# A change to a kernel

A Trainium2 kernel in raw Bass. Each change is traced through the code before it is run; then its result is given, and at the end why.

## The inputs

From the reference program:

~~~python
D_MODEL = 1024
BATCH = 1
SEQ = 128
DEPTH = 2
DEC_BATCH = 1
DEC_SEQ = 256
PAST_LEN = 128
GRID_W = 64
N_MIXERS = 2
N_HYENA_LAYERS = (DEPTH + 1) // 2
N_ATTN_LAYERS = DEPTH // 2
SHORT_CONV = 3
FILTER_HIDDEN = 64
N_BANDS = 16
POS_EMB_DIM = 1 + 2 * N_BANDS
DECAY_TARGET = 1e-2
FAST_DECAY_PCT = 0.3
SLOW_DECAY_PCT = 1.5
N_HEADS = 16
HEAD_DIM = D_MODEL // N_HEADS
WIN_ROWS = 8
WIN_COLS = 16
Q_BLOCK = 128
N_GROUPS = 4
EXPERTS_PER_GROUP = 4
N_EXPERTS = N_GROUPS * EXPERTS_PER_GROUP
TOP_K = 2
D_EXPERT = 512
DEEPNORM_ALPHA = (2 * DEPTH) ** 0.25
DEEPNORM_BETA = (8 * DEPTH) ** -0.25
LN_EPS = 1e-5
kernel_name = 'hybrid_hyena_natten_hmoe_diffusion_step'
~~~

The reference program's inputs, by name, type and shape:

~~~text
x_prompt: float32 [1, 128, 1024]
x_sample: float32 [1, 256, 1024]
cache_k: float32 [1, 1, 16, 128, 64]
cache_v: float32 [1, 1, 16, 128, 64]
c: float32 [1, 1024]
c_ctx: float32 [1024]
w_ada: float32 [2, 1024, 6144]
b_ada: float32 [2, 6144]
ln_g: float32 [2, 2, 1024]
ln_b: float32 [2, 2, 1024]
hy_w_in: float32 [1, 1024, 3072]
hy_b_in: float32 [1, 3072]
hy_conv_w: float32 [1, 3, 3072]
hy_conv_b: float32 [1, 3072]
hy_f_w1: float32 [1, 33, 64]
hy_f_b1: float32 [1, 64]
hy_f_w2: float32 [1, 64, 64]
hy_f_b2: float32 [1, 64]
hy_f_w3: float32 [1, 64, 2048]
hy_f_freq: float32 [1, 64]
hy_decay: float32 [1, 2048]
hy_d: float32 [1, 1024]
hy_w_out: float32 [1, 1024, 1024]
hy_b_out: float32 [1, 1024]
na_w_qkv: float32 [1, 1024, 3072]
na_b_qkv: float32 [1, 3072]
na_rpb: float32 [1, 16, 15, 31]
na_w_out: float32 [1, 1024, 1024]
na_b_out: float32 [1, 1024]
moe_w_group: float32 [2, 1024, 4]
moe_b_group: float32 [2, 4]
moe_w_expert: float32 [2, 1024, 16]
moe_b_expert: float32 [2, 16]
moe_w_up: float32 [2, 16, 1024, 1024]
moe_w_down: float32 [2, 16, 512, 1024]
~~~

## The kernel

This version passes the check below. Parts that the changes do not touch are left out, as marked.

~~~python
import math
from contextlib import ExitStack
import numpy as np
import concourse.bass as bass
from concourse import mybir
D = 1024
KT = D // 128
PROMPT, SAMPLE = 128, 256
TOK = PROMPT + SAMPLE
TT = TOK // 128
COND = [0, 1, 1]
DEPTH = 2
# ... lines 13 to 15 left out
PAIRS = HEADS // 2
EXPERTS, GROUPS, PER_GROUP = 16, 4, 4
FE = 512
SLOT_TOK = 32
MAX_NB = TOK // SLOT_TOK
MAX_BLOCKS = 2 * TOK // SLOT_TOK + EXPERTS
FH, FEAT = 64, 33
ALPHA = (2 * DEPTH) ** 0.25
# ... lines 24 to 26 left out
TILE_AT = [1, PROMPT + 2, PROMPT + 2 + 128]
NEG = -1.0e30
RING = 6
# ... lines 30 to 53 stand in the diff
            W_COUNT.append(loads[slot])
            W_PREV.append(last.get(slot))
            last[slot] = len(W_SLOT) - 1
place_weights()
def ending(l):
    return [(f"out{l}_00", 1), (f"out{l}_01", 1), (f"out{l}_10", 1), (f"xf{l}_0", 2), (f"out{l}_11", 1), (f"logit{l}_0", 1), (f"tok{l}_0", 2),
            (f"out{l}_20", 1), (f"xf{l}_1", 2), (f"out{l}_21", 1), (f"logit{l}_1", 1), (f"tok{l}_1", 2),
            (f"gf{l}", 1), (f"xf{l}_2", 2), (f"logit{l}_2", 1), (f"tok{l}_2", 2), (f"rank{l}", 1)]
G_AT = {}
_at = 0
# ... lines 64 to 73 stand in the diff
    shift = 0
    for first, fixed, bank in (("out0_00", "xf0_2", 4), ("xm1_0", "xm1_0", 0), ("out1_00", "xf1_2", 4)):
        if g >= G_AT[first]:
            shift = bank - G_AT[fixed] % 8
    return (g + shift) % 8
def ada_row(n):
    return 0 if n == 0 else 2 * n - 1
def ada_col(n, count):
# ... lines 82 to 85 left out
V_COLS = 312
MLP_W1, MLP_W2, MLP_COL = TOK, TOK + FH, TOK + 3 * FH
MLP_COLS = MLP_COL + 3
# ... lines 89 to 93 left out
def shape_constants():
# ... lines 95 to 101 left out
    cp, sp = tables(PROMPT)
# ... lines 103 to 124 left out
def side_by_side(A, feat, cols):
    vectors = np.concatenate([A[n].reshape(-1, 128) for n in ("b_ada", "c_ctx", "c")]
                             + [A["na_b_qkv"][0, 0:2 * D].reshape(-1, 128)]
                             + [A[n].reshape(-1, 128) for n in ("hy_b_in", "hy_conv_w", "hy_conv_b", "ln_g", "ln_b")])
    first = np.concatenate([vectors.T, np.eye(128, dtype=np.float32), cols], axis=1)
    mlp = np.zeros((128, MLP_COLS), np.float32)
    mlp[:FEAT, 0:TOK] = feat
    mlp[:FEAT, MLP_W1:MLP_W1 + FH] = A["hy_f_w1"][0]
    for half in range(2):
# ... lines 134 to 140 stand in the diff
    band = (col[None] >= start[:, None]) & (col[None] < start[:, None] + WIN_COLS)
    row = np.arange(ROWS)
    dr = row[None] - row[:, None] + WIN_ROWS - 1
    dc = np.clip(col[None] - col[:, None], 1 - WIN_COLS, WIN_COLS - 1) + WIN_COLS - 1
    table = np.concatenate([rpb.reshape(HEADS, -1), np.full((HEADS, 1), NEG, np.float32)], axis=1)
    where = dr[:, None, :, None] * (2 * WIN_COLS - 1) + dc[None, :, None, :]
    where = np.where(band[None, :, None, :], where, table.shape[1] - 1).reshape(2, 128, SAMPLE)
    laid = table[:, where].reshape(PAIRS, 2, 2, 128, SAMPLE).transpose(2, 0, 3, 1, 4)
    return np.ascontiguousarray(laid.reshape(2 * PAIRS, 128, 2, SAMPLE))
def build(nc, A, y_prompt, y_sample, new_k, new_v):
# ... lines 151 to 153 left out
    AX = mybir.AxisListType.X
    ctx = ExitStack()
    with ctx:
        origin = (nc.sbuf_base + 31) // 32 * 32
        def at(name, shape, offset, dt=f32):
            return nc.alloc_sbuf_tensor_at(name, shape, dt, offset=origin + offset)
        RA = RING * 16384
        RX0 = RA + 12288 + 12384
        RTOK = RX0 + 12384
        RK = RTOK + 12288
        RM = RK + 24576
        RS = RM + 15872
        ring = [at(f"ring{r}", [128, 4096], r * 16384) for r in range(RING)]
# ... lines 167 to 173 left out
        mlp = at("mlp", [128, MLP_COLS], RA)
# ... lines 175 to 195 left out
        rows = at("rows", [128, 3, D], RK)
# ... lines 197 to 202 left out
        P = at("P", [128, 3, 2, 384], RM + 4096)
# ... lines 204 to 245 left out
        gate = at("gate", [128, 2, D], o)
# ... lines 247 to 249 left out
        first = at("first", [128, V_COLS + 136], o); o += 4 * V_COLS + 544
        VT, ident, cols = first[:, 0:V_COLS], first[:, V_COLS:V_COLS + 128], first[:, V_COLS + 128:V_COLS + 136]
        mod = [at(f"mod{l}", [128, 48, 2], o + 384 * l) for l in range(2)]; o += 768
# ... lines 253 to 258 left out
        credit = at("credit", [128, 8], o); o += 32
        fold = at("fold", [128, 8, 2], o - 32 - 192)
        assert origin + o <= nc.sbuf_usable_end, (origin + o, nc.sbuf_usable_end)
        ps = [ctx.enter_context(nc.psum_tensor(f"bank{i}", [128, 512], f32)) for i in range(8)]
        def sem(name):
            return ctx.enter_context(nc.semaphore(name))
        w_loaded = [sem(f"w_loaded{r}") for r in range(RING + EXTRA)]
        expert_done = [sem(f"expert_done{l}") for l in range(DEPTH)]
        group_ready = sem("group_ready")
        evacuated = [sem(f"evacuated{b}") for b in range(8)]
        first_in, x_in, filt_in, rows_in, rows_moe_in, moe_in, att_in, dft_in = (
# ... lines 270 to 275 stand in the diff
        tmp_ready, Y_moved = sem("tmp_ready"), sem("Y_moved")
        ftmp_ready, hsum_ready = sem("ftmp_ready"), sem("hsum_ready")
        dabs_ready, guards_ready, z_ready, z_used, u_ready, Y_ready = (
            sem(n) for n in ("dabs_ready", "guards_ready", "z_ready", "z_used", "u_ready", "Y_ready"))
        var_ready, sd_ready, mean_ready, norm_done, ln_done, dve_step = (
            sem(n) for n in ("var_ready", "sd_ready", "mean_ready", "norm_done", "ln_done", "dve_step"))
        ex_ready, ex_done, M_ready, nb_ready, idx_ready = (
            sem(n) for n in ("ex_ready", "ex_done", "M_ready", "nb_ready", "idx_ready"))
        s_ready, max_ready, p_ready, rden_ready, t_ready, pv_done, o_evac, bias_in, pad_ready = (
            sem(n) for n in ("s_ready", "max_ready", "p_ready", "rden_ready", "t_ready", "pv_done", "o_evac",
                             "bias_in", "pad_ready"))
        pt_ready = [sem(f"pt_ready{i}") for i in range(2)]
        scaled = [sem(f"scaled{i}") for i in range(2)]
        bias_in = [sem(f"bias_in{i}") for i in range(3)]
        kv_out = sem("kv_out")
        spread_ready, spread_evac, wk_ready, acc_ready, eye_ready, affine_half, pool_ln, eps_ready = (
            sem(n) for n in ("spread_ready", "spread_evac", "wk_ready", "acc_ready", "eye_ready", "affine_half", "pool_ln", "eps_ready"))
        y_out = sem("y_out")
        slots_cleared = [sem(f"slots_cleared{l}") for l in range(DEPTH)]
        slots = [nc.dram_tensor(f"slots{l}", [(MAX_BLOCKS + 4) * SLOT_TOK, D], f32).ap() for l in range(DEPTH)]
        moe_sems = []
        for l in range(DEPTH):
            moe_sems.append({n: sem(f"{n}{l}") for n in (
# ... lines 299 to 303 left out
        def acc_spans(t):
            if t < 2:
                return [(acc_at(t, o), slice(256 * o, 256 * o + 256)) for o in range(4)]
# ... lines 307 to 312 stand in the diff
            eng.wait_ge(group_ready, g + 1)
        def wait_evacuated(eng, g):
            eng.wait_ge(evacuated[g % 8], g // 8 + 1)
        def wait_all_evacuated(eng, end):
            for g in range(end - 8, end):
                wait_evacuated(eng, g)
        @block.sync
        def _(sp):
            def last_group(j):
                for seg, _, _, count in COND_SEG:
                    if 0 <= j - W_AT[seg] < count:
                        return G_AT[seg] + ada_row(j - W_AT[seg])
                for l in range(DEPTH):
                    if 0 <= j - W_AT[f"out{l}"] < OUT_W:
                        return G_AT[f"out{l}_2{j - W_AT[f'out{l}']}"]
# ... lines 328 to 335 stand in the diff
                    return
                for l in range(DEPTH):
                    m = W_AT[f"moe{l}"]
# ... lines 339 to 344 stand in the diff
                sp.dma_start(w_view(i, k, 4096 // k), src.rearrange("(k p) n -> p k n", p=128)
                             ).then_inc(w_loaded[W_SLOT[i]], 16)
            def load_biases():
                sp.wait_ge(ln_done, TT * 2)
                for m in range(2 * PAIRS):
                    if m >= 3:
                        sp.wait_ge(max_ready, 2 * (PAIRS + m - 2))
                    sp.dma_start(bm[:, m % 3, :, 0:SAMPLE], A["na_bias"][m]).then_inc(bias_in[m % 3], 16)
            def experts(l):
                up, down = A["moe_w_up"][l], A["moe_w_down"][l]
                first = W_AT[f"moe{l}"]
                def piece(i, src):
                    sp.dma_start(w_view(i, 4, 1024), src.rearrange("o (k p) n -> p (o k) n", p=128)
                                 ).then_inc(w_loaded[W_SLOT[i]], 16)
                S = moe_sems[l]
                for i in range(MOE_W):
# ... lines 361 to 363 left out
                    if i < RING:
                        wait_slot_free(first + i)
                    elif i == RING:
                        sp.wait_ge(group_ready, G_AT[f"tok{l}_2"] + 2)
                        sp.wait_ge(ln_done, TT * (2 * l + 1))
                    elif i == RING + 3:
                        sp.wait_ge(S["slots_filled"], 96)
                        sp.wait_ge(S["gathered"], 3)
                    elif i == RING + 4:
                        sp.wait_ge(S["x_added"], 1)
                    elif i >= RING + EXTRA:
                        sp.wait_ge(expert_done[l], (i - RING - EXTRA) // 3 + 1)
                    piece(first + i, up[e:e + 1, c * 512:(c + 1) * 512, :] if c < 2 else down[e:e + 1, :, :])
            def rows_after_experts(l):
                sp.wait_ge(expert_done[l], EXPERTS - 1)
                for src, r in ((A["ln_g"][l, 1], 1), (A["ln_b"][l, 1], 2)):
                    sp.dma_start(rows_moe[:, r, :], bass.AP(src.tensor, src.offset, [[0, 128], [1, D]])).then_inc(rows_moe_in, 16)
            def cond(k):
# ... lines 382 to 387 stand in the diff
            for d in range(2):
                sp.dma_start(fw3[d * FH:(d + 1) * FH, :], A["hy_f_w3"][0][:, d * D:(d + 1) * D]).then_inc(filt_in, 16)
            cond(0)
            cond(1)
# ... lines 392 to 412 stand in the diff
            rows_after_experts(1)
            for t in (1, 2, 0):
                if t == 0:
                    sp.wait_ge(pool_ln, 1)
                else:
                    sp.wait_ge(ln_done, 3 * TT + t)
                dst = y_prompt[0] if t == 0 else y_sample[0, (t - 1) * 128:t * 128, :]
                sp.dma_start(dst, x[:, t, :]).then_inc(y_out, 16)
            sp.wait_ge(y_out, 48)
        @block.gpsimd
        def _(pool):
# ... lines 424 to 434 left out
            def clear_slots(l):
                pool.dma_start(slots[l].rearrange("(a p) d -> p a d", p=SLOT_TOK),
                               A["k_zero"].unsqueeze(1).to_broadcast([SLOT_TOK, MAX_BLOCKS + 4, D])).then_inc(slots_cleared[l], 16)
            pool.wait_ge(group_ready, G_AT["in_1"] + 4)
# ... lines 439 to 446 left out
            def load_rows(l, bias):
                row_to_all(rows[:, 0, :], bias, D).then_inc(rows_in, 16)
# ... lines 449 to 505 left out
        def _(pe):
# ... lines 507 to 512 left out
            def cond(name, l, n0, count):
                for n in range(count + 1):
                    if n < count:
                        i = W_AT[name] + n
                        out = bank(G_AT[name] + ada_row(n))
                        wait_weights(pe, i)
                        w = w_view(i, 8, 512)
                        for k in range(KT):
                            q = slice(32 * (k % 4), 32 * (k % 4) + 32)
                            last = mm(out[q, :], scond[:, k, :], w[:, k, :], k < 4, k >= 4)
                        last.then_inc(group_ready, 1)
                    if n >= 1:
                        out = bank(G_AT[name] + ada_col(n - 1, count))
                        wait_evacuated(pe, G_AT[name] + ada_row(n - 1))
                        for f in range(4):
                            last = mm(out[:, 2 * f:2 * f + 2],
                                      arow_at[l][:, (n0 + n - 1) % 2, f * 128:(f + 1) * 128], cond_sum[:])
                        last.then_inc(group_ready, 1)
            def gates(name, l, first_col, conds=(0, 1)):
                for c in conds:
                    for h in range(2):
                        g = G_AT[name] + 2 * (c - conds[0]) + h
                        out = bank(g)
                        for j in range(4):
                            col = mod[l][:, first_col + 4 * h + j, c:c + 1]
                            last = mm(out[:, j * 128:(j + 1) * 128], col.to_broadcast([128, 128]), ident[:])
                        last.then_inc(group_ready, 1)
# ... lines 540 to 593 left out
            wait_all_evacuated(pe, G_AT["xm0"] + KT)
            for s in range(IN_W):
# ... lines 596 to 598 left out
                for f in range(4):
                    out = bank(G_AT[f"in_{s}"] + f)
                    for k in range(KT):
                        last = mm(out[:, 0:TOK], w[:, k, f * 128:(f + 1) * 128], hT0[:, k, :], k == 0, k == KT - 1)
                    last.then_inc(group_ready, 1)
                if s == 0:
                    pe.wait_ge(dft_in, 32)
                    for q in range(3):
# ... lines 607 to 613 stand in the diff
            for n in range(6):
# ... lines 615 to 621 stand in the diff
                out = bank(G_AT["inv"] + j)
                js = slice(j * 128, (j + 1) * 128)
                mm(out[:, 0:128], Y[:, 0, 0, js], Cpi, True, False)
# ... lines 625 to 631 left out
            pe.wait_ge(mod_ready, 2)
            gates("gm0", 0, 16)
            wait_all_evacuated(pe, G_AT["out0_00"])
            def project_out(l, src):
# ... lines 636 to 643 left out
                def turn(t):
# ... lines 645 to 650 left out
                def logits(t):
                    out = bank(G_AT[f"logit{l}_{t}"])
                    for h in range(2):
                        wait_evacuated(pe, G_AT[f"xf{l}_{t}"] + h)
# ... lines 655 to 683 left out
            def moe(l):
# ... lines 685 to 713 left out
                first = W_AT[f"moe{l}"]
# ... lines 715 to 794 left out
            project_out(0, yT)
            moe(0)
            pe.wait_ge(norm_done, 2 * TT + 2)
# ... lines 798 to 812 stand in the diff
                    out = bank(G_AT["qk"] + 4 * s + f)
                    for k in range(KT):
# ... lines 815 to 821 stand in the diff
                    out = bank(G_AT["v"] + TT * h + t)
                    for k in range(KT):
                        last = mm(out[:, :], hT[:, k, t * 128:(t + 1) * 128], w[:, k, :], k == 0, k == KT - 1)
                    last.then_inc(group_ready, 1)
            for h in range(2):
                out = bank(G_AT["kctx"] + h)
# ... lines 828 to 833 stand in the diff
            def scores(u):
                t, j = divmod(u, PAIRS)
                if u >= 2:
# ... lines 837 to 885 left out
        def _(act):
            act.wait_ge(first_in, 16)
            act.wait_ge(scond_zero, 1)
            nc.scalar.activation(scond[:, :, 0:2].rearrange("p k c -> p c k"),
                                 VT[:, V_CC:V_CC + 16].rearrange("p (c k) -> p c k", c=2), ACT.Silu).then_inc(scond_ready, 1)
            def cond(name, l, n0, count):
                for n in range(count + 1):
                    if n < count:
                        g = G_AT[name] + ada_row(n)
                        wait_group(act, g)
                        nc.scalar.activation(arow_at[l][:, (n0 + n) % 2, :], ps[bank_of(g)][:, :], ACT.Copy
                                             ).then_inc(evacuated[g % 8], 1)
                    if n >= 1:
                        g = G_AT[name] + ada_col(n - 1, count)
                        f = 4 * (n0 + n - 1)
                        wait_group(act, g)
                        nc.scalar.activation(mod[l][:, f:f + 4, :].rearrange("p f c -> p (f c)"), ps[bank_of(g)][:, 0:8],
                                             ACT.Copy).then_inc(evacuated[g % 8], 1)
# ... lines 904 to 910 left out
            nc.scalar.activation(mh2[:], marg[:], ACT.Sin).then_inc(mh_ready, 1)
            decays(1)
            cond(*COND_SEG[0])
# ... lines 914 to 919 stand in the diff
                    wait_group(act, g)
                    nc.scalar.activation(K[:, q, 1, h * 512:(h + 1) * 512], ps[bank_of(g)][:, :], ACT.Copy).then_inc(evacuated[g % 8], 1)
            def modulate_odd(name, l, shift, scale, dst=hT):
                for j in range(1, KT, 2):
                    g = G_AT[name] + j
                    wait_group(act, g)
                    for c, (a, b) in enumerate(((0, PROMPT), (PROMPT, TOK))):
                        last = nc.scalar.activation(dst[:, j, a:b], ps[bank_of(g)][:, a:b], ACT.Identity,
                                                    bias=mod[l][:, shift + j, c:c + 1], scale=mod[l][:, scale + j, c:c + 1])
                    last.then_inc(evacuated[g % 8], 1)
            act.wait_ge(mod_ready, 1)
# ... lines 931 to 934 left out
            for n in range(24):
# ... lines 936 to 939 left out
                for a, b, at_ in SEQ_AT:
                    last = nc.scalar.activation(zt[:, n % 2, at_:at_ + b - a], ps[bank_of(g)][:, a:b], ACT.Identity,
                                                bias=VT[:, V_BIN + n:V_BIN + n + 1])
                last.then_inc(evacuated[g % 8], 1)
                if n == 3:
# ... lines 945 to 952 stand in the diff
                g = G_AT["ut"] + n
# ... lines 954 to 960 stand in the diff
                nc.scalar.activation(sd[:, 0, t:t + 1], mv[:, t, 1:2], ACT.Sqrt, bias=credit[:, 7:8]).then_inc(sd_ready, 1)
                act.wait_ge(mean_ready, TT * n + t + 1)
                if n % 2 == 1 and t == 0:
                    act.wait_ge(var_ready, TT * n + 2)
                spans = [(x[:, t, hs], hs) for hs in (slice(0, 512), slice(512, 1024))] if n % 2 == 0 else acc_spans(t)
                for i, (src, cs) in enumerate(spans):
                    ins = nc.scalar.activation(x[:, t, cs], src, ACT.Identity, bias=sd[:, 2, t:t + 1], scale=sd[:, 0, t:t + 1])
                    if len(spans) == 2 or i % 2 == 1:
                        ins.then_inc(norm_done, 1)
            def modulate_upper(name, l, shift, scale, t):
# ... lines 971 to 976 left out
                last.then_inc(evacuated[g % 8], 1)
            def rows_of(l, t):
                for h in range(2):
                    g = G_AT[f"tok{l}_{t}"] + h
                    wait_group(act, g)
                    nc.scalar.activation(tok[:, t, :].rearrange("a (j m p) -> a m j p", j=4, m=KT)[:, 4 * h:4 * h + 4, :, :],
                                         ps[bank_of(g)][:, :].rearrange("a (m j p) -> a m j p", m=4, j=4), ACT.Copy
                                         ).then_inc(evacuated[g % 8], 1)
            def moe(l):
# ... lines 986 to 995 left out
                nc.scalar.activation(gate_s[:].rearrange("p c n -> p (c n)"), ps[bank_of(g)][:, :], ACT.Copy).then_inc(evacuated[g % 8], 1)
# ... lines 997 to 1009 left out
                def load_rows(n, b):
                    act.wait_ge(S["xgT_ready"], n - 1)
                    for j in range(4):
                        act.dma_start(group_row[b][32 * j:32 * j + 32, :],
                                      slots[l][bass.ds(n * SLOT_TOK, SLOT_TOK), 256 * j:256 * j + 256]).then_inc(S[f"rows{b}_in"], 16)
                def gated(g):
                    act.wait_ge(S["up_ready"], g + 1)
                    nc.scalar.activation(sa[:], ps[0][:, 0:128], ACT.Silu).then_inc(S["sa_ready"], 1)
# ... lines 1018 to 1043 left out
                if l == 0:
                    modulate_upper("xm1_0", 1, 0, 8, 0)
                normalize(2 * l + 1, 2)
                if l == 0:
                    modulate_upper("xm1_1", 1, 0, 8, 1)
                    modulate_upper("xm1_2", 1, 0, 8, 2)
# ... lines 1050 to 1055 stand in the diff
                nc.scalar.activation(kT[:, j, :], ps[bank_of(g)][:, 0:TOK], ACT.Identity,
                                     bias=VT[:, V_BQK + KT + j:V_BQK + KT + j + 1]).then_inc(evacuated[g % 8], 1)
            for g in (G_AT["v"], G_AT["v"] + TT):
# ... lines 1059 to 1061 left out
            for h in range(2):
                g = G_AT["kctx"] + h
                wait_group(act, g)
                nc.scalar.activation(kst[:, h * 512:(h + 1) * 512], ps[bank_of(g)][:, :], ACT.Copy).then_inc(evacuated[g % 8], 1)
            for h in range(2):
                wait_evacuated(act, G_AT["kctx"] + h)
# ... lines 1068 to 1070 left out
            def exponentials(u):
                for i in range(2):
                    m = slice(2 * u + i, 2 * u + i + 1)
                    act.wait_ge(max_ready, 2 * u + i + 1)
                    if u < PAIRS:
                        if u >= 3 and i == 0:
                            act.wait_ge(t_ready, u - 2)
                        ins = nc.scalar.activation(P[:, u % 3, i, 0:128], ps[2 * (u % 2) + i][:, 0:128], ACT.Exp,
                                                   bias=nmax[:, m], accum_out=den[:, m])
                    else:
                        ins = nc.scalar.activation(P[:, u % 3, i, :], P[:, u % 3, i, :], ACT.Exp, bias=nmax[:, m],
                                                   scale=-1.0, accum_out=den[:, m])
                    ins.then_inc(p_ready, 1)
# ... lines 1084 to 1088 left out
                nc.scalar.activation(PT[:, u % 2, 0, 0:n], ps[4][:, 0:n], ACT.Copy).then_inc(pt_ready[0], 1)
            for n in range(units + 2):
                if n < units:
# ... lines 1092 to 1097 stand in the diff
        def _(dve):
            v = nc.vector
            steps = [0]
            def link(ins):
                steps[0] += 1
                ins.then_inc(dve_step, 1)
                dve.wait_ge(dve_step, steps[0])
            v.memset(scond[:], 0.0).then_inc(scond_zero, 1)
            v.memset(credit[:, 7:8], LN_EPS).then_inc(eps_ready, 1)
            dve.wait_ge(first_in, 16)
# ... lines 1108 to 1115 stand in the diff
                for a in (8, 32):
                    if first <= a < to:
                        link(v.tensor_scalar_add(mod[l][:, a:a + 8, :], mod[l][:, a:a + 8, :], 1.0))
                        if (l, a) != (0, 8):
                            norm = 8 * (2 * l if a == 32 else 2 * l - 1)
                            ln_g, ln_b = (VT[:, at_ + norm:at_ + norm + 8].unsqueeze(2).to_broadcast([128, 8, 2]) for at_ in (V_LNG, V_LNB))
# ... lines 1122 to 1127 stand in the diff
            c2 = float(np.round((two_pi - c1) * 2 ** 20) / 2 ** 20)
            c3 = float(np.float32(two_pi - c1 - c2))
            magic = float(1.5 * 2 ** 23)
            for n in range(2):
                g = G_AT[f"mlp{n}"]
# ... lines 1133 to 1135 left out
                v.tensor_scalar(arg, ps[bank_of(g)][p, 0:TOK], fcol[p, n:n + 1], fcol[p, 2:3], ALU.add, ALU.mult
                                ).then_inc(evacuated[g % 8], 1)
# ... lines 1138 to 1147 left out
            for t in range(TT):
                dve.wait_ge(decay_ready, t + 1)
                for h in range(2):
# ... lines 1151 to 1155 left out
                    for d in range(2):
                        wait_group(dve, g + d)
                        v.tensor_tensor(ftmp[n % 2][:, d, :], ps[bank_of(g + d)][:, :],
                                        decay[:, t, d * D + h * 512:d * D + (h + 1) * 512], ALU.mult
                                        ).then_inc(evacuated[(g + d) % 8], 1)
                    wait_evacuated(dve, g)
                    wait_evacuated(dve, g + 1)
                    v.memset(credit[:, 0:2], 0.0).then_inc(ftmp_ready, 2)
# ... lines 1164 to 1176 left out
            def gates(name):
                for n in range(4):
                    g = G_AT[name] + n
                    wait_group(dve, g)
                    v.tensor_copy(gate[:, n // 2, (n % 2) * 512:(n % 2 + 1) * 512], ps[bank_of(g)][:, :]).then_inc(evacuated[g % 8], 1)
            def modulate_even(name, l, shift, scale, dst=hT):
                for j in range(0, KT, 2):
# ... lines 1184 to 1188 left out
                    last.then_inc(evacuated[g % 8], 1)
            dve.wait_ge(mod_ready, 1)
# ... lines 1191 to 1193 left out
            for n in range(24):
# ... lines 1195 to 1198 left out
                W = PAD - 2
# ... lines 1200 to 1204 left out
                v.scalar_tensor_tensor(out=dst, in0=z[:, 2:2 + W], scalar=tap[2], in1=a[:, 1:1 + W],
                                       op0=ALU.mult, op1=ALU.add).then_inc(z_used, 1)
# ... lines 1207 to 1211 left out
                if part == 2:
                    ins = v.tensor_tensor(uT[:, j, 1:1 + W], uT[:, j, 1:1 + W], a[:, 1:1 + W], ALU.mult)
                    if j == KT - 1:
# ... lines 1215 to 1220 stand in the diff
                gc = G_AT[f"dft{n}"]
                wait_group(dve, gc)
                wait_group(dve, gc + 1)
# ... lines 1224 to 1226 left out
                link(v.tensor_tensor(Y[:, q, 0, hs], uc[:, :], K[:, q, 0, hs], ALU.mult))
                v.tensor_tensor(ytmp[n % 2][:, 0, :], us[:, :], K[:, q, 1, hs], ALU.mult).then_inc(tmp_ready, 1)
                v.tensor_tensor(Y[:, q, 1, hs], uc[:, :], K[:, q, 1, hs], ALU.mult).then_inc(evacuated[gc % 8], 1)
                dve.wait_ge(evacuated[gc % 8], gc // 8 + 1)
                v.tensor_tensor(ytmp[n % 2][:, 1, :], us[:, :], K[:, q, 0, hs], ALU.mult).then_inc(evacuated[(gc + 1) % 8], 1)
                wait_evacuated(dve, gc + 1)
                if h == 0:
                    v.memset(credit[:, 5:6], 0.0).then_inc(tmp_ready, 1)
                    v.tensor_tensor(Y[:, q, 1, hs], Y[:, q, 1, hs], ytmp[n % 2][:, 1, :], ALU.add).then_inc(Y_ready, 1)
# ... lines 1236 to 1243 stand in the diff
                g = G_AT["inv"] + j
                wait_group(dve, g)
                for a, b, at_ in SEQ_AT:
# ... lines 1247 to 1257 stand in the diff
            def center(n, t):
                dve.wait_ge(sd_ready, TT * n + t + 1)
                link(v.reciprocal(sd[:, 0, t:t + 1], sd[:, 0, t:t + 1]))
                v.tensor_scalar(sd[:, 2, t:t + 1], mv[:, t, 0:1], sd[:, 0, t:t + 1], -1.0, ALU.mult, ALU.mult
                                ).then_inc(mean_ready, 1)
            def affine_g(t, r):
                link(v.tensor_tensor(x[:, t, :], x[:, t, :], r[:, 1, :], ALU.mult))
            def affine_b(t, r):
                v.tensor_tensor(x[:, t, :], x[:, t, :], r[:, 2, :], ALU.add).then_inc(ln_done, 1)
            def modulate_lower(name, l, shift, scale, t):
# ... lines 1268 to 1273 left out
                last.then_inc(evacuated[g % 8], 1)
            def add_logits(l, t):
# ... lines 1276 to 1278 left out
                ins = v.tensor_tensor(Lg[:, t, :], ps[bank_of(g)][:, 0:20], br[:], ALU.add)
                ins.then_inc(evacuated[g % 8], 1)
                dve.wait_ge(evacuated[g % 8], g // 8 + 1)
# ... lines 1282 to 1320 left out
            def moe(l):
# ... lines 1322 to 1397 left out
                def group(g, rows_sem, count, src):
                    dve.wait_ge(S["sa_ready"], g + 1)
                    v.tensor_tensor(he[:], sa[:], ps[0][:, 128:256], ALU.mult).then_inc(S["he_ready"], 1)
                    dve.wait_ge(S["he_ready"], g + 1)
                    v.transpose(heT[:], he[:]).then_inc(S["heT_ready"], 1)
                    dve.wait_ge(rows_sem, count)
                    turned(src[:])
                    dve.wait_ge(S["srow_ready"], g + 1)
                    v.scalar_tensor_tensor(out=ohk[:], in0=pos_all[:, 0, :], scalar=srow[:], in1=wk_all[:, 0, :],
                                           op0=ALU.is_equal, op1=ALU.mult).then_inc(S["ohk_ready"], 1)
                    dve.wait_ge(S["combined"], g * 2 + 2)
                    v.scalar_tensor_tensor(out=ohT[:].rearrange("p t n -> p (t n)"), in0=pos_all[:, 1, :], scalar=srow[:],
                                           in1=wk_all[:, 1, :], op0=ALU.is_equal, op1=ALU.mult).then_inc(S["ohk_ready"], 1)
# ... lines 1411 to 1422 left out
                for t in range(TT):
                    spans = acc_spans(t)
                    for i, (src, _) in enumerate(spans):
# ... lines 1426 to 1428 left out
                        center(2 * l + 1, t - 1)
                center(2 * l + 1, 2)
            residual(0)
# ... lines 1432 to 1442 stand in the diff
                affine_g(t, rows_moe)
                affine_b(t, rows_moe)
            for j in range(KT):
                g = G_AT["qk"] + j
# ... lines 1447 to 1452 stand in the diff
                h, t = divmod(n, TT)
# ... lines 1454 to 1459 stand in the diff
                for i in range(2):
                    S, m = ps[2 * (u % 2) + i], nmax[:, 2 * u + i:2 * u + i + 1]
                    if u < PAIRS:
                        ins = v.reduce_max(m, S[:, 0:PROMPT], AX, negate=True)
                    else:
# ... lines 1465 to 1468 left out
                        ins = v.tensor_tensor_reduce(P[:, u % 3, i, :], S[:, 0:384], bm[:, (u - PAIRS) % 3, i, :], -1.0, 3.0e38,
                                                     ALU.add, ALU.min, m)
                    ins.then_inc(max_ready, 1)
# ... lines 1472 to 1530 left out
~~~

## The check

Each version is built for the chip and then run in the instruction-level simulator with its race detector on. The run must end, and the outputs must be finite and agree with the reference within bounds. A version can fail by a data race, a semaphore race, a deadlock, NaN or inf, wrong values, a read of memory that it has not written, or a refusal by the build. The simulator fills memory that was never written with NaN and refuses most reads of bytes that still belong to an earlier tile. The race detector takes semaphore waits and drains, with what follows from them, as order. Queue order serves between TensorE's matmuls and transposes, except in the row-tile case below; on another engine it does not order a compute instruction's write after an earlier compute instruction's read, whatever the distance. It also counts as data races, when nothing orders them, two engines on one PSUM bank and 32-partition quadrant, reads included; two matmuls from different row tiles of one tiling mode into one bank and quadrant; and two Pool instructions in which different Q7 cores both read or both write the same 16 partitions, the cores being counted from each operand's start partition. A wait on an engine's compute instruction covers its earlier compute instructions. Most reads of SBUF or PSUM bytes last written under another tensor's name are refused, padding included.

## Change 1, to the kernel above

~~~diff
--- before.py
+++ after.py
@@ -30,24 +30,33 @@
 EXTRA = 5
 ADA_W, IN_W, OUT_W, QKV_W = 12, 6, 2, 6
 MOE_W = 3 * EXPERTS
-COND_SEG = [("cond0", 0, 0, 1), ("cond1", 0, 1, 1), ("cond2", 0, 2, 2),
-            ("cond3", 0, 4, 3), ("cond4", 0, 7, 3), ("cond5", 0, 10, 2), ("cond6", 1, 0, 3), ("cond7", 1, 3, 3), ("cond8", 1, 6, 3),
-            ("cond9", 1, 9, 1), ("cond10", 1, 10, 1), ("cond11", 1, 11, 1)]
+COND_SEG = [("cond0", 0, 0, 1), ("cond1", 0, 1, 1), ("cond2", 0, 2, 2), ("cond3", 0, 11, 1),
+            ("cond4", 1, 0, 1), ("cond5", 1, 1, 1), ("cond6", 1, 2, 1), ("cond7", 1, 3, 1)]
+DOTS = [[4, 5, 6, 7, 8, 9, 10], [4, 5, 6, 7, 8, 9, 10, 11]]
+DOT_ROWS = [4 * len(pieces) for pieces in DOTS]
+LOAD_ORDER = ["cond0", "cond1", "cond2", "in_0", "sb0", "dot0_4", "in_1", "dot0_5", "dot0_6", "in_2", "dot0_7", "in_3", "dot0_8",
+              "in_4", "dot0_9", "cond3", "in_5", "dot0_10", "cond4", "cond5", "cond6", "cond7", "out0", "moe0",
+              "sb1", "qkv_0", "dot1_4", "dot1_5", "qkv_1", "dot1_6", "dot1_7", "qkv_2", "dot1_8", "dot1_9", "qkv_3", "dot1_10", "dot1_11",
+              "qkv_4", "qkv_5", "out1", "moe1"]
+LAST_DOTS = [f"dot{l}_{DOTS[l][-1]}" for l in range(DEPTH)]
+PIECES = {"cond2": 2, "out0": OUT_W, "out1": OUT_W, "moe0": MOE_W, "moe1": MOE_W}
 W_AT, W_SLOT, W_COUNT, W_PREV = {}, [], [], []
 def place_weights():
-    turn, last, loads = list(range(RING)), {}, {}
-    at = 0
-    for name, n in ([("cond0", 1), ("cond1", 1), ("cond2", 2)]
-                    + [p for s in range(IN_W) for p in ((f"in_{s}", 1), (f"cond{3 + s}", COND_SEG[3 + s][3]))]
-                    + [("cond9", 1), ("cond10", 1), ("cond11", 1), ("out0", OUT_W), ("moe0", MOE_W), ("qkv", QKV_W), ("out1", OUT_W), ("moe1", MOE_W)]):
+    free, held, last, loads = list(range(RING)), [], {}, {}
+    for name in LOAD_ORDER:
+        n = PIECES.get(name, 1)
         W_AT[name] = len(W_SLOT)
         if name.startswith("moe"):
-            turn = turn[at % RING:] + turn[:at % RING] + [RING + s for s in range(EXTRA)]
+            turn = free + [RING + s for s in range(EXTRA)]
             slots = [turn[s % len(turn)] for s in range(MOE_W)]
-            turn, at = [s for s in slots[-len(turn):] if s < RING], 0
+            free = [s for s in slots[-len(turn):] if s < RING]
         else:
-            slots = [turn[(at + s) % RING] for s in range(n)]
-            at += n
+            slots = []
+            for _ in range(n):
+                slots.append(free.pop(0))
+                (held if name.startswith("sb") else free).append(slots[-1])
+            if name in LAST_DOTS:
+                free.append(held.pop())
         for slot in slots:
             loads[slot] = loads.get(slot, 0) + 1
             W_SLOT.append(slot)
@@ -64,10 +73,10 @@
 for _name, _n in [("mlp0", 1), ("mlp1", 1), ("filt0", 4), ("cond0", 2), ("filt1", 4), ("cond1", 2), ("filt2", 4), ("cond2", 4),
                   ("xm0", 8),
                   *[p for s in range(IN_W) for p in ((f"in_{s}", 4), *([(f"filtK{q}", 4) for q in range(3)] if s == 0 else []),
-                                                     (f"cond{3 + s}", 2 * COND_SEG[3 + s][3]))],
-                  ("ut", 6), ("dft0", 2), ("dft1", 2), ("cond9", 2), ("dft2", 2), ("dft3", 2), ("cond10", 2),
-                  ("dft4", 2), ("dft5", 2), ("cond11", 2), ("inv", 8), ("gm0", 4), *ending(0),
-                  ("xm1_0", 2), ("xm1_1", 2), ("gm1a", 2), ("xm1_2", 2), ("gm1b", 2), ("qk", 16), ("v", 6), ("kctx", 2), *ending(1)]:
+                                                     *([(f"cond{s - 1}", 2)] if s >= 4 else []))],
+                  ("ut", 6), ("dft0", 2), ("dft1", 2), ("cond5", 2), ("dft2", 2), ("dft3", 2), ("cond6", 2),
+                  ("dft4", 2), ("dft5", 2), ("cond7", 2), ("inv", 8), ("gm0", 4), *ending(0),
+                  ("xm1_0", 2), ("xm1_1", 2), ("xm1_2", 2), ("qk", 16), ("v", 6), ("kctx", 2), ("gm1a", 2), ("gm1b", 2), *ending(1)]:
     G_AT[_name] = _at
     _at += _n
 def bank_of(g):
@@ -134,7 +143,9 @@
         mlp[0:FH, MLP_W2 + half * FH:MLP_W2 + (half + 1) * FH] = A["hy_f_w2"][0]
     for i, n in enumerate(("hy_f_b1", "hy_f_b2", "hy_f_freq")):
         mlp[:, MLP_COL + i] = np.tile(A[n][0], 2)
-    return {"k_first": np.ascontiguousarray(first, np.float32), "k_mlp": mlp}
+    rows = {f"k_ada{l}": np.ascontiguousarray(A["w_ada"][l][:, 512 * DOTS[l][0]:512 * DOTS[l][-1] + 512].T) for l in range(DEPTH)}
+    conds = np.concatenate([A["c_ctx"].reshape(-1), A["c"].reshape(-1)])
+    return {"k_first": np.ascontiguousarray(first, np.float32), "k_mlp": mlp, "k_cond": np.ascontiguousarray(conds, np.float32), **rows}
 def neighbour_bias(rpb):
     col = np.arange(GRID_W)
     start = np.clip(col - WIN_COLS // 2, 0, GRID_W - WIN_COLS)
@@ -270,6 +281,7 @@
             sem(n) for n in ("first_in", "x_in", "filt_in", "rows_in", "rows_moe_in", "moe_in", "att_in", "dft_in"))
         scond_ready, mod_ready, scond_zero = sem("scond_ready"), sem("mod_ready"), sem("scond_zero")
         cond_sum_ready = sem("cond_sum_ready")
+        sb_ready, dot_done = sem("sb_ready"), sem("dot_done")
         marg_ready, mh_ready, decay_ready, taps_ready = (
             sem(n) for n in ("marg_ready", "mh_ready", "decay_ready", "taps_ready"))
         mlp_in, dabs_in, hdif_ready = sem("mlp_in"), sem("dabs_in"), sem("hdif_ready")
@@ -307,6 +319,8 @@
             return [(ps[6 + h][:, :], slice(512 * h, 512 * h + 512)) for h in range(2)]
         def w_view(i, k, n):
             return ring[W_SLOT[i]][:, :].rearrange("p (k n) -> p k n", k=k)
+        def cond_rows(l):
+            return ring[W_SLOT[W_AT[f"sb{l}"]]]
         def wait_weights(eng, i):
             eng.wait_ge(w_loaded[W_SLOT[i]], 16 * W_COUNT[i])
         def wait_group(eng, g):
@@ -328,8 +342,9 @@
                 for s in range(IN_W):
                     if j == W_AT[f"in_{s}"]:
                         return G_AT[f"in_{s}"] + 3
-                s = j - W_AT["qkv"]
-                return G_AT["qk"] + 4 * s + 3 if s < 4 else G_AT["v"] + TT * (s - 4) + TT - 1
+                for s in range(QKV_W):
+                    if j == W_AT[f"qkv_{s}"]:
+                        return G_AT["qk"] + 4 * s + 3 if s < 4 else G_AT["v"] + TT * (s - 4) + TT - 1
             def wait_slot_free(i):
                 j = W_PREV[i]
                 if j is None:
@@ -339,6 +354,13 @@
                     if m <= j < m + MOE_W:
                         sp.wait_ge(expert_done[l], (j - m) // 3 + 1)
                         return
+                    if j == W_AT[f"sb{l}"]:
+                        sp.wait_ge(dot_done, len(DOTS[0]) + l * len(DOTS[1]))
+                        return
+                    for r, n in enumerate(DOTS[l]):
+                        if j == W_AT[f"dot{l}_{n}"]:
+                            sp.wait_ge(dot_done, l * len(DOTS[0]) + r + 1)
+                            return
                 sp.wait_ge(group_ready, last_group(j) + 1)
             def load(i, src, k):
                 wait_slot_free(i)
@@ -382,6 +404,23 @@
                 seg, l, n0, count = COND_SEG[k]
                 for n in range(count):
                     load(W_AT[seg] + n, A["w_ada"][l][:, (n0 + n) * 512:(n0 + n + 1) * 512], 8)
+            def load_named(name):
+                kind, _, n = name.partition("_")
+                if name.startswith("cond"):
+                    cond(int(name[4:]))
+                elif kind == "in":
+                    load(W_AT[name], A["hy_w_in"][0][:, int(n) * 512:(int(n) + 1) * 512], 8)
+                elif kind == "qkv":
+                    load(W_AT[name], A["na_w_qkv"][0][:, int(n) * 512:(int(n) + 1) * 512], 8)
+                elif kind.startswith("dot"):
+                    l = int(kind[3:])
+                    r = 512 * (int(n) - DOTS[l][0])
+                    load(W_AT[name], A[f"k_ada{l}"][r:r + 512, :], 4)
+                else:
+                    i = W_AT[name]
+                    wait_slot_free(i)
+                    sp.dma_start(ring[W_SLOT[i]][:, 0:2 * D], bass.AP(A["k_cond"].tensor, A["k_cond"].offset, [[0, 128], [1, 2 * D]])
+                                 ).then_inc(w_loaded[W_SLOT[i]], 16)
             sp.dma_start(first[:], A["k_first"]).then_inc(first_in, 16)
             sp.dma_start(mlp[:], A["k_mlp"]).then_inc(mlp_in, 16)
             sp.dma_start(dabs[:], bass.AP(A["hy_decay"].tensor, A["hy_decay"].offset, [[0, 128], [1, 2 * D]])).then_inc(dabs_in, 16)
@@ -392,21 +431,18 @@
             cond(2)
             sp.dma_start(x[:, 0, :], A["x_prompt"][0]).then_inc(x_in, 16)
             sp.dma_start(x[:, 1:3, :], A["x_sample"][0].rearrange("(t p) d -> p t d", p=128)).then_inc(x_in, 16)
-            for s in range(IN_W):
-                load(W_AT[f"in_{s}"], A["hy_w_in"][0][:, s * 512:(s + 1) * 512], 8)
-                if s == 0:
+            for name in LOAD_ORDER[LOAD_ORDER.index("in_0"):LOAD_ORDER.index("out0")]:
+                load_named(name)
+                if name == "in_0":
                     sp.dma_start(dft[:], A["k_dft"]).then_inc(dft_in, 16)
                     sp.dma_start(skip[:], bass.AP(A["hy_d"].tensor, A["hy_d"].offset, [[0, 128], [1, D]])).then_inc(dft_in, 16)
-                cond(3 + s)
-            for k in (9, 10, 11):
-                cond(k)
             for s in range(OUT_W):
                 load(W_AT["out0"] + s, A["hy_w_out"][0][:, s * 512:(s + 1) * 512], 8)
             experts(0)
-            for s in range(QKV_W):
-                if s == 3:
+            for name in LOAD_ORDER[LOAD_ORDER.index("sb1"):LOAD_ORDER.index("out1")]:
+                if name == "qkv_1":
                     rows_after_experts(0)
-                load(W_AT["qkv"] + s, A["na_w_qkv"][0][:, s * 512:(s + 1) * 512], 8)
+                load_named(name)
             for s in range(OUT_W):
                 load(W_AT["out1"] + s, A["na_w_out"][0][:, s * 512:(s + 1) * 512], 8)
             experts(1)
@@ -607,7 +643,8 @@
                         for h in range(2):
                             out = [bank(G_AT[f"filtK{q}"] + 2 * h + r) for r in range(2)]
                             spectrum_into(out, q, h, hsum, hdif)
-                cond(*COND_SEG[3 + s])
+                if s >= 4:
+                    cond(*COND_SEG[s - 1])
             pe.wait_ge(u_ready, 1)
             to_tokens("ut", lambda j, t: uT[:, j, TILE_AT[t]:TILE_AT[t] + 128])
             wait_all_evacuated(pe, G_AT["dft0"])
@@ -615,7 +652,7 @@
                 out = [bank(G_AT[f"dft{n}"] + r) for r in range(2)]
                 spectrum_into(out, n // 2, n % 2, tok, tok)
                 if n % 2 == 1:
-                    cond(*COND_SEG[9 + n // 2])
+                    cond(*COND_SEG[5 + n // 2])
             pe.wait_ge(Y_ready, 3)
             pe.wait_ge(Y_moved, 9)
             for j in range(KT):
@@ -798,15 +835,13 @@
             turn_tile("xm1_0", x_block, 0)
             pe.wait_ge(norm_done, 2 * TT + 4)
             turn_tile("xm1_1", x_block, 1)
-            gates("gm1a", 1, 16, (0,))
             pe.wait_ge(norm_done, 2 * TT + 6)
             turn_tile("xm1_2", x_block, 2)
-            gates("gm1b", 1, 16, (1,))
             for t in range(TT):
                 for h in range(2):
                     wait_evacuated(pe, G_AT[f"xm1_{t}"] + h)
             for s in range(4):
-                i = W_AT["qkv"] + s
+                i = W_AT[f"qkv_{s}"]
                 wait_weights(pe, i)
                 w = w_view(i, 8, 512)
                 for f in range(4):
@@ -815,7 +850,7 @@
                         last = mm(out[:, 0:TOK], w[:, k, f * 128:(f + 1) * 128], hT[:, k, :], k == 0, k == KT - 1)
                     last.then_inc(group_ready, 1)
             for h in range(2):
-                i = W_AT["qkv"] + 4 + h
+                i = W_AT[f"qkv_{4 + h}"]
                 wait_weights(pe, i)
                 w = w_view(i, 8, 512)
                 for t in range(TT):
@@ -828,6 +863,9 @@
                 for j in range(4):
                     last = nc.tensor.transpose(out[:, j * 128:(j + 1) * 128], kT[:, 4 * h + j, 0:128], ident[:])
                 last.then_inc(group_ready, 1)
+            pe.wait_ge(mod_ready, 3)
+            gates("gm1a", 1, 16, (0,))
+            gates("gm1b", 1, 16, (1,))
             wait_all_evacuated(pe, G_AT["out1_00"])
             pe.wait_ge(att_in, 48)
             units = TT * PAIRS
@@ -914,6 +952,10 @@
             decays(2)
             cond(*COND_SEG[1])
             cond(*COND_SEG[2])
+            def condition_rows(l):
+                wait_weights(act, W_AT[f"sb{l}"])
+                both = cond_rows(l)[:, 0:2 * D]
+                nc.scalar.activation(both, both, ACT.Silu).then_inc(sb_ready, 1)
             def spectrum_sin(q):
                 for h in range(2):
                     g = G_AT[f"filtK{q}"] + 2 * h + 1
@@ -945,8 +987,10 @@
                     act.wait_ge(taps_ready, 3)
                     for q in range(3):
                         spectrum_sin(q)
-                if n % 4 == 3:
-                    cond(*COND_SEG[3 + n // 4])
+                if n == 2:
+                    condition_rows(0)
+                if n % 4 == 3 and n > 16:
+                    cond(*COND_SEG[n // 4 - 1])
             act.wait_ge(z_used, 24)
             act.wait_ge(u_ready, 1)
             for n in range(6):
@@ -954,7 +998,7 @@
                 wait_group(act, g)
                 nc.scalar.activation(tok[:, n // 2, (n % 2) * 512:(n % 2 + 1) * 512], ps[bank_of(g)][:, :], ACT.Copy
                                      ).then_inc(evacuated[g % 8], 1)
-            for k in (9, 10, 11):
+            for k in (5, 6, 7):
                 cond(*COND_SEG[k])
             def normalize(n, t):
                 act.wait_ge(var_ready, TT * n + t + 1)
@@ -1050,6 +1094,7 @@
             act.wait_ge(eps_ready, 1)
             act.wait_ge(mod_ready, 2)
             moe(0)
+            condition_rows(1)
             for j in range(KT):
                 g = G_AT["qk"] + KT + j
                 wait_group(act, g)
@@ -1092,6 +1137,7 @@
                     exponentials(n)
                 if n >= 2:
                     turned(n - 2)
+            act.wait_ge(mod_ready, 3)
             moe(1)
             act.wait_ge(kv_out, 32)
         @block.vector
@@ -1108,8 +1154,9 @@
             v.tensor_reduce(cond_sum[:], ident[:].rearrange("p (j m) -> p m j", m=32)[:, 0:2, :], AX, ALU.add
                             ).then_inc(cond_sum_ready, 1)
             def cond_done(l, first, to, seg):
-                name, _, _, count = seg
-                wait_all_evacuated(dve, G_AT[name] + 2 * count)
+                if seg is not None:
+                    name, _, _, count = seg
+                    wait_all_evacuated(dve, G_AT[name] + 2 * count)
                 link(v.tensor_tensor(mod[l][:, first:to, :], mod[l][:, first:to, :],
                                      VT[:, V_ADA + 48 * l + first:V_ADA + 48 * l + to].unsqueeze(2
                                      ).to_broadcast([128, to - first, 2]), ALU.add))
@@ -1122,6 +1169,23 @@
                             link(v.tensor_tensor(fold[:], mod[l][:, a:a + 8, :], ln_b, ALU.mult))
                             link(v.tensor_tensor(mod[l][:, a - 8:a, :], mod[l][:, a - 8:a, :], fold[:], ALU.add))
                             link(v.tensor_tensor(mod[l][:, a:a + 8, :], mod[l][:, a:a + 8, :], ln_g, ALU.mult))
+            def dot_row(l, r):
+                p, q = divmod(r, 4)
+                n = DOTS[l][p]
+                i = W_AT[f"dot{l}_{n}"]
+                if r == 0:
+                    dve.wait_ge(sb_ready, l + 1)
+                if q == 0:
+                    wait_weights(dve, i)
+                scratch = cond_rows(l)[:, 2 * D:3 * D]
+                for c in range(2):
+                    ins = v.tensor_tensor_reduce(scratch, w_view(i, 4, D)[:, q, :], cond_rows(l)[:, c * D:(c + 1) * D], 1.0, 0.0,
+                                                 ALU.mult, ALU.add, mod[l][:, 4 * n + q, c:c + 1])
+                    if q == 3 and c == 1:
+                        ins.then_inc(dot_done, 1)
+                        dve.wait_ge(dot_done, l * len(DOTS[0]) + p + 1)
+                    else:
+                        link(ins)
             dve.wait_ge(mlp_in, 16)
             two_pi = 2.0 * math.pi
             c1 = float(np.float32(6.28125))
@@ -1215,6 +1279,9 @@
                         ins.then_inc(u_ready, 1)
                     else:
                         link(ins)
+                if n >= 3:
+                    for r in range(DOT_ROWS[0] * (n - 3) // 21, DOT_ROWS[0] * (n - 2) // 21):
+                        dot_row(0, r)
             for n in range(6):
                 q, h = divmod(n, 2)
                 hs = slice(h * 512, (h + 1) * 512)
@@ -1236,8 +1303,8 @@
                     dve.wait_ge(Y_ready, q + 1)
                 else:
                     v.memset(credit[:, 5:6], 0.0).then_inc(tmp_ready, 1)
-            cond_done(0, 16, 48, COND_SEG[5])
-            cond_done(1, 0, 48, COND_SEG[11])
+            cond_done(0, 16, 48, COND_SEG[3])
+            cond_done(1, 0, 16, COND_SEG[7])
             v.memset(credit[:, 4:5], 0.0).then_inc(mod_ready, 1)
             dve.wait_ge(mod_ready, 2)
             for j in range(KT):
@@ -1247,11 +1314,6 @@
                     last = v.tensor_tensor(yT[:, j, a:b], ps[bank_of(g)][:, a:b], x0T[:, j, at_:at_ + b - a], ALU.mult)
                 last.then_inc(evacuated[g % 8], 1)
             gates("gm0")
-            def gates_b():
-                for n in range(2):
-                    g = G_AT["gm1b"] + n
-                    wait_group(dve, g)
-                    v.tensor_copy(gate[:, 1, n * 512:(n + 1) * 512], ps[bank_of(g)][:, :]).then_inc(evacuated[g % 8], 1)
             def spread_of(n, t, spans):
                 link(v.bn_aggr(mv[:, t, :], st[:, t, 0:spans, :].rearrange("p a b -> p (a b)")))
                 v.memset(credit[:, 6:7], 0.0).then_inc(var_ready, 1)
@@ -1432,11 +1494,6 @@
             moe(0)
             for t in range(TT):
                 modulate_lower(f"xm1_{t}", 1, 0, 8, t)
-            for n in range(2):
-                g = G_AT["gm1a"] + n
-                wait_group(dve, g)
-                v.tensor_copy(gate[:, 0, n * 512:(n + 1) * 512], ps[bank_of(g)][:, :]).then_inc(evacuated[g % 8], 1)
-            gates_b()
             dve.wait_ge(rows_moe_in, 32)
             for t in range(TT):
                 wait_group(dve, G_AT[f"xm1_{t}"] + 1)
@@ -1447,6 +1504,12 @@
                 wait_group(dve, g)
                 v.tensor_scalar(qT[:, j, :], ps[bank_of(g)][:, 0:TOK], VT[:, V_BQK + j:V_BQK + j + 1], DH ** -0.5,
                                 ALU.add, ALU.mult).then_inc(evacuated[g % 8], 1)
+                for r in (2 * j, 2 * j + 1):
+                    dot_row(1, r)
+            for r in range(2 * KT, DOT_ROWS[1]):
+                dot_row(1, r)
+            cond_done(1, 16, 48, None)
+            v.memset(credit[:, 4:5], 0.0).then_inc(mod_ready, 1)
             dve.wait_ge(att_in, 48)
             for n in range(6):
                 g = G_AT["v"] + n
@@ -1454,6 +1517,11 @@
                 hs = slice(h * 512, (h + 1) * 512)
                 wait_group(dve, g)
                 v.tensor_tensor(tok[:, t, hs], ps[bank_of(g)][:, :], bv[:, hs], ALU.add).then_inc(evacuated[g % 8], 1)
+            for c, name in enumerate(("gm1a", "gm1b")):
+                for h in range(2):
+                    g = G_AT[name] + h
+                    wait_group(dve, g)
+                    v.tensor_copy(gate[:, c, h * 512:(h + 1) * 512], ps[bank_of(g)][:, :]).then_inc(evacuated[g % 8], 1)
             units = TT * PAIRS
             def maximum(u):
                 dve.wait_ge(s_ready, u + 1)
~~~

### Trace

1. Hunks, in order.
   - `COND_SEG` shrinks to eight segments. `DOTS`, `LOAD_ORDER` and a `free`/`held` slot allocator are added.
   - `G_AT` loses groups, and gm1a/gm1b move behind kctx.
   - The constants gain `k_ada0`, `k_ada1` and `k_cond`. `sb_ready` and `dot_done` are new semaphores.
   - SP: slot waits for sb and dot pieces, `load_named`, and the new load order.
   - PE: cond calls re-indexed, gm1 gates moved behind `mod_ready` 3.
   - ACT: `condition_rows`, cond indices, a wait on `mod_ready` 3.
   - DVE: `dot_row`, an optional segment in `cond_done`, moved gate copies.

2. Do the columns cover mod exactly? In layer 0, matmul pieces are n=0,1,2,3,11 and dots are 4..10, giving mod columns 0..15, 44..47 and 16..43. In layer 1, conds are 0..3 and dots 4..11, giving 0..15 and 16..47. Each is covered once.

3. Are the dot values right? `k_ada0` is [3584, 1024], transposed. `load(..., 4)` puts row 128q+p at partition p, block q. The write goes to `mod[l][:, 4 * n + q, c:c + 1]`, the feature 512n+128q+p. `k_cond` has c_ctx first, like the c=0 column of `scond`. The argument order matches the passing call `-1.0, 3.0e38, ALU.add, ALU.min, m`, so 1.0 is the scale and 0.0 the start value of the sum. Everything is fp32, and all operands start at partition 0, which satisfies the quadrant rule.

4. Layer 0 slots: cond0→0, cond1→1, cond2→2,3, in_0→4, sb0→5 (held), dot4→0, in_1→1, dot5→2, dot6→3, in_2→4, dot7→0, in_3→1, dot8→2, in_4→3, dot9→4, cond3→0, in_5→1, dot10→2, cond4→3, cond5→4, cond6→0, cond7→1. Slot 5 returns after dot10. All six are free for moe0, so the turn length is 11 and the wait at `i >= RING + EXTRA` still fits.

5. Can SP and DVE lock each other? Rows are 28*(n-3)//21 up to 28*(n-2)//21: n=3 does row 0, n=23 does rows 26 and 27. Piece p starts at n=3p+3 and ends at n=3p+5.
   - dot7 needs dot_done 1 (n=5) and is used at n=12.
   - in_4 needs dot_done 3 (n=11) and is used from n=16.
   - cond3 needs 4 (n=14). dot10 needs 5 (n=17) and is used at n=21. cond5 needs 6 (n=20).

   Every piece those trips consume stands earlier in the SP order. sb0 has no predecessor; ACT converts it at n=2 and DVE asks at n=3. No cycle forms.

6. Group numbers: cond2 ends at 22, xm0 at 30, in_0 at 34, filtK at 46, in_4 at 58, cond3 at 62, in_5 at 64, cond4 at 68, ut at 70, cond5 at 80, cond6 at 86, cond7 at 92, inv at 94. PE calls `COND_SEG[s - 1]` for s=4,5. ACT calls `COND_SEG[n // 4 - 1]` at n=19,23. Both give 3 and 4, and later 5,6,7. `cond_done(1, 0, 16, COND_SEG[7])` waits for groups up to 93, after which mod[1] 0..15 is complete.

7. Is `arow_at[0]` still free at n=19? Its last layer 0 use was at n=11 before. Its definition is left out, so an overlay by data written between those points cannot be settled here. Layer 1 keeps its late use.

8. Scratch and in-place Silu: `both` is ring floats 0..2047 and scratch is 2048..3071 of the same `ring` tensor. DVE waits `sb_ready` l+1, and ACT waits the load, which waited for the slot. Successive dots overwrite scratch, but each is followed by `link` or a wait on `dot_done`. The held slot is reused only after `dot_done` 7 or 15. This also orders its ACT accesses.

9. Layer 1 slots, F0..F5 being the free ones: sb1 F0, qkv_0 F1, dot4 F2, dot5 F3, qkv_1 F4, dot6 F5, dot7 F1, qkv_2 F2, dot8 F3, dot9 F4, qkv_3 F5, dot10 F1, dot11 F2, qkv_4 F3, qkv_5 F4. DVE ends piece 0 at j=1, piece 1 at j=3, piece 2 at j=5, piece 3 at j=7. qkv_2 needs dot_done 8 (j=1), while qT j=0..7 needs only qkv_0 and qkv_1. dot11 needs group qk+11, whose banks are freed by xm1 and qT evacuations. The later rows have their loads. dot5 waits expert_done 16 ahead of `rows_after_experts(0)`. PE's experts need nothing from that load, and DVE asks for `rows_moe_in` only after moe(0). The order progresses.

10. Banks after moe(0): xm1_0 takes 0,1, xm1_1 2,3, xm1_2 now 4,5 instead of 6,7, and qk starts at 6. Tile 2's accumulator is in ps[6], ps[7]. xm1_2 and qk both follow `pe.wait_ge(norm_done, 2 * TT + 6)`, so ACT's normalisation has read all accumulators. Eight groups on, qk meets bank 0, with `wait_evacuated` on xm1 already passed.

11. Moved gates: PE waits `mod_ready` 3, incremented by the memset after the linked ops of `cond_done(1, 16, 48, None)`. DVE gets there without v's evacuation. Next it empties v, then gm1. gm1a shares an evacuation semaphore with v's first group, and DVE has passed that by then. `wait_all_evacuated(pe, G_AT["out1_00"])` covers v4, v5, kctx and gm1, and by semaphore value the earlier v groups. Attention scores then start on empty banks, and DVE's later gate reads follow `s_ready`.

12. `fold` is now written in layer 1's projection phase. It lies 192 bytes before `credit`, the size of a [128, 48] fp32 tensor such as `den`. The declaration is left out. If it is `den`, the first accumulator write comes after `max_ready`, which DVE raises later. Any tensor holding values from moe(0) into moe(1) would be damaged, though nothing printed shows one.

13. ACT's `mod_ready` 3 before moe(1) protects bias and scale of xf1. DVE reads mod[1] itself after `link`. Writes to mod[1] 16..47 do not overlap xm1's reads of 0..15. Pool's att loads are left out, so a dependence there on gate evacuation cannot be checked.

14. Weighing: every printed dependency closes. The riskiest new access is the dot reading a ring piece and the held rows while SP refills slots. `sp.wait_ge(dot_done, l * len(DOTS[0]) + r + 1)` and its sb counterpart close it. What remains are the unseen overlays of `arow_at[0]` and `fold`. A race would be the likeliest failure. The forecast is a pass.

Verdict before the run: it passes the check (chance of passing: 77 in 100).

### Result

The version passed the check. It also gave the right result on a Trainium2 chip.

## Why change 1 passed

A near version deadlocked:

~~~text
DeadlockException: Deadlock detected!
simulate(): machine quiescent with 17 timeline(s) still parked — deadlock:
  core 0 I-182: parked on SemWait { wait: SyncWait { sync_type: semaphore, id: 135, ant_name: Some("dot_done"), wait_mode: sem_ge_imm, wait_value: Some(7), wait_reg: None }, receive_overhead_ns: 0 }
  core 0 I-499: parked on SemWait { wait: SyncWait { sync_type: semaphore, id: 143, ant_name: Some("tmp_ready"), wait_mode: sem_ge_imm, wait_value: Some(1), wait_reg: None }, receive_overhead_ns: 35 }
[cut]
~~~

From that version to this one:

~~~diff
--- before.py
+++ after.py
@@ -39,19 +39,23 @@
               "sb1", "qkv_0", "dot1_4", "dot1_5", "qkv_1", "dot1_6", "dot1_7", "qkv_2", "dot1_8", "dot1_9", "qkv_3", "dot1_10", "dot1_11",
               "qkv_4", "qkv_5", "out1", "moe1"]
+LAST_DOTS = [f"dot{l}_{DOTS[l][-1]}" for l in range(DEPTH)]
 PIECES = {"cond2": 2, "out0": OUT_W, "out1": OUT_W, "moe0": MOE_W, "moe1": MOE_W}
 W_AT, W_SLOT, W_COUNT, W_PREV = {}, [], [], []
 def place_weights():
-    turn, last, loads = list(range(RING)), {}, {}
-    at = 0
+    free, held, last, loads = list(range(RING)), [], {}, {}
     for name in LOAD_ORDER:
         n = PIECES.get(name, 1)
         W_AT[name] = len(W_SLOT)
         if name.startswith("moe"):
-            turn = turn[at % RING:] + turn[:at % RING] + [RING + s for s in range(EXTRA)]
+            turn = free + [RING + s for s in range(EXTRA)]
             slots = [turn[s % len(turn)] for s in range(MOE_W)]
-            turn, at = [s for s in slots[-len(turn):] if s < RING], 0
+            free = [s for s in slots[-len(turn):] if s < RING]
         else:
-            slots = [turn[(at + s) % RING] for s in range(n)]
-            at += n
+            slots = []
+            for _ in range(n):
+                slots.append(free.pop(0))
+                (held if name.startswith("sb") else free).append(slots[-1])
+            if name in LAST_DOTS:
+                free.append(held.pop())
         for slot in slots:
             loads[slot] = loads.get(slot, 0) + 1
~~~

The easiest break is the slot of the condition rows. `sb0` is read by every layer 0 dot, so `wait_slot_free` for its slot's next owner asks `dot_done` for `len(DOTS[0])`, 7. That owner must therefore come after `dot0_10` in `LOAD_ORDER`.

The near version rotates all six slots: `cond0` 0, `cond1` 1, `cond2` 2 and 3, `in_0` 4, `sb0` 5, `dot0_4` 0, `in_1` 1, `dot0_5` 2, `dot0_6` 3, `in_2` 4, `dot0_7` 5. Loading `dot0_7` then waits for 7, but only three dot pieces are loaded, so `dot_done` stops at 3. The message shows this wait, `dot_done` value 7. The parked `tmp_ready` wait is likely downstream, since DVE never reaches the Y loop.

This version puts sb slots in `held` and returns them with `if name in LAST_DOTS: free.append(held.pop())`. `dot0_7` takes slot 0 and needs only `dot_done` 1. Slot 5 goes next to the second `out0` piece, after all seven dots are loaded. The same holds for `sb1`. The rule comes from the code: SP issues in list order, so a load must not wait on work that needs a later load.

The trace in hindsight. The forecast was right. Steps 4, 5 and 9 decided it: the held slot and the `dot_done` values 1, 3, 4, 5, 6 and 8 recount correctly. Step 6 is false in its list under "ends": "in_4 at 58" is its start, the end is 62, and the later entries are starts too; its range "groups up to 93" is right. Steps 7, 12 and 13 rested on left-out lines (`arow_at`, the tensor under `fold`, Pool's loads). The pass settles those doubts for the checked run, and the chip gave the right result.

To carry over. When a buffer in a load ring is read by many later pieces, place the slots by hand and check that its slot's next load stands, in issue order, after the last piece whose consumption frees it.
